# A change to a kernel

A Trainium2 kernel in raw Bass. Each change is traced through the code before it is run; then its result is given, and at the end why.

## The inputs

From the reference program:

~~~python
D_MODEL = 1024
BATCH = 1
SEQ = 512
DEPTH = 1
GRID_W = 64
CTX_LEN = 256
D_MIX = D_MODEL
GLA_WIDTH = D_MIX // 2
POOL_WIDTH = D_MIX - GLA_WIDTH
GLA_HEADS = 4
GLA_DV = GLA_WIDTH // GLA_HEADS
GLA_DK = GLA_DV // 2
GLA_QK = GLA_HEADS * GLA_DK
GATE_RANK = 16
GATE_NORMALIZER = 16.0
GLA_CHUNK = 64
POOL_GROUPS = 4
POOL_GC = POOL_WIDTH // POOL_GROUPS
POOL_WINDOWS = (2, 4, 8, 16)
N_EXPERTS = 32
TOP_K = 4
D_FF = D_MODEL
SWIGLU_LIMIT = 7.0
SWIGLU_ALPHA = 1.702
EXPERT_BLOCK = 128
N_MOD = 6
EPS = 1e-6
D_IN = 2 * GLA_QK + 2 * GLA_WIDTH + 2 * GATE_RANK + POOL_WIDTH
SPLIT_POINTS = (GLA_QK, 2 * GLA_QK, 2 * GLA_QK + GLA_WIDTH, 2 * GLA_QK + 2 * GLA_WIDTH,
                2 * GLA_QK + 2 * GLA_WIDTH + GATE_RANK, 2 * GLA_QK + 2 * GLA_WIDTH + 2 * GATE_RANK)
CHUNK = 64
D_MIX_2 = D_MODEL
N_GROUPS = 4
GW = D_MIX_2 // N_GROUPS
HEAD_DIM = 64
N_HEADS_GROUP = GW // HEAD_DIM
ATTN_LEFT_CHUNKS = 8
N_BAND = ATTN_LEFT_CHUNKS + 1
REL_CLIP = 256
NEG_INF = -1e30
def setup_inputs(seed=0):
    out = dict(first_inputs(seed))
    for name, value in second_inputs(seed + 1).items():
        if name != "x":
            out[name + "_2"] = value
    return out
def setup_inputs(seed=0):
    import zlib
    import numpy as np
    out = dict(_drawn_inputs(seed))
    spreads = {}
    factors = {'norm_mix_w': 3.553,
     'gla_norm_w': 6.421,
     'b_router': 20.713,
     'b_gu': 33.716,
     'b_down': 39.03,
     'attn_rel_bias_2': 2.909,
     'rwkv_w2_2': 4.448,
     'rwkv_a0_2': 2.799,
     'rwkv_ln_b_2': 5.35,
     'lru_ba_2': 64.0,
     'lru_bx_2': 41.637,
     'norm_mlp_w': 8.0}
    for name, (base, spread) in spreads.items():
        noise = np.random.default_rng([zlib.crc32(name.encode()), seed]).standard_normal(out[name].shape)
        drawn = base * np.exp(spread * noise) if base else spread * noise
        out[name] = __import__('jax').numpy.asarray(drawn.astype(out[name].dtype))
    for name, factor in factors.items():
        out[name] = (out[name] * factor).astype(out[name].dtype)
    return out
~~~

## The kernel

This version passes the check below. Parts that the changes do not touch are left out, as marked.

~~~python
from contextlib import ExitStack
import numpy as np
import concourse.bass as bass
from concourse import mybir
F32 = mybir.dt.float32
# ... lines 6 to 11 stand in the diff
P = 128
D = 1024
KD = D // P
T = 512
TT = T // P
CTX = 256
TC = T + CTX
NT = TC // P
CH = 64
# ... lines 21 to 24 left out
VEC = {}
# ... lines 26 to 33 left out
    VEC[_name] = NVEC
    NVEC += _rows
SLOTS = 6
# ... lines 37 to 41 left out
class Weights:
    def __init__(self, nc, top, k, a):
        self.buf = k.W
        self.jobs = []
        self.first = {}
        def add(name, views, words):
            self.first[name] = len(self.jobs)
            self.jobs += [(v, w) for v, w in zip(views, words)]
# ... lines 50 to 63 left out
        self.slot = [home(n) for n in range(len(self.jobs))]
        self.loaded = [top.enter_context(nc.semaphore(f"weights_loaded_{s}")) for s in range(SLOTS)]
        self.used = top.enter_context(nc.semaphore("weights_used"))
    def tile(self, n):
        kk, w = self.jobs[n][1]
        s = self.slot[n]
        return self.buf[:, s * SLOT:s * SLOT + kk * w].rearrange("p (k n) -> p k n", k=kk)
# ... lines 71 to 85 left out
class Kit:
# ... lines 87 to 90 left out
    def semaphore(self, name):
        self.count += 1
        self.taken.append(self.nc.alloc_semaphore(name=f"{name}_{self.count}"))
# ... lines 94 to 102 left out
    def link(ins):
        count[0] += 1
        ins.then_inc(sem, 1)
        eng.wait_ge(sem, count[0])
    return link
def scratch(k, slot, offset, *dims):
    lo = slot * SLOT + offset
    v = k.W[:, lo:lo + int(np.prod(dims))]
    if len(dims) == 1:
        return v
    names = "abcd"[:len(dims)]
    return v.rearrange(f"p ({' '.join(names)}) -> p {' '.join(names)}", **dict(zip(names, dims)))
PROJ_POOL, PROJ_K, PROJ_Q, PROJ_V, PROJ_G, PROJ_END = 0, 4, 8, 10, 16, 20
STATE_TILES = (4, 5, 0, 3, 1, 2)
# ... lines 117 to 123 stand in the diff
    with ExitStack() as st:
        sem = lambda n: k.semaphore(n)
        sb = lambda n, s, d=F32: st.enter_context(nc.sbuf_tensor(n, s, d))
        slot = [scratch(k, s, 0, KD, 512) for s in range(3)] + [scratch(k, 3, 2048, KD, 512)]
# ... lines 128 to 137 left out
        hT = hT_flat.rearrange("p (k t) -> p k t", k=KD)
# ... lines 139 to 141 left out
        S, S_ctx = k.turned[:, :].rearrange("p (n q c) -> p n q c", n=XCH, q=4), k.high[:, 0:1024].rearrange("p (s q c) -> p s q c", s=2, q=4)
# ... lines 143 to 148 left out
        kT_flat = kT[:].rearrange("p m t -> p (m t)")
# ... lines 150 to 155 left out
        junk, rows, rows2, brows = late[:, 0:D], late[0:2 * KD, D:D + P], late[:, D + P:D + 2 * P], late[0:48, D + 2 * P:D + 3 * P]
# ... lines 157 to 159 left out
        ms, rt = sb("ms", [P, NT]), sb("rt", [P, NT])
        oms = sb("o_ms", [P, TT, 4])
        strips = scratch(k, 4, 2048, 2, 4, KD, SUB)
        bias = scratch(k, 3, 0, 3 * D)[0:96, :]
        wr, wrs, shp = (late[:, 256 * i:256 * (i + 1)].rearrange("p (k e) -> p k e", k=KD) for i in range(3))
        ru, ones = late[:, 768:896], late[:, 896:1024]
# ... lines 166 to 188 stand in the diff
        x_in = [sem(f"x_in_{i}") for i in range(NT)]
        res_in = sem("residual_in")
        c_turn, c_cols, sig_done, narrow_done, v_turn, v_cols, v_zero, gk_zero = (sem(n) for n in ("c_turn", "c_cols", "sig_done", "narrow_done", "v_turn", "v_cols", "v_zero", "w_gk_zero"))
        sq, msd, sd, xnd, x_turn, x_out, vch, modx = (sem(n) for n in ("sq", "mean_sq", "sd", "xn_done", "x_turn", "x_out", "vch", "modulated"))
        mm, rowd, picked, turn, cold, halfd = (sem(n) for n in ("ada_mm", "ada_rows", "pick_ready", "ada_turn", "ada_cols", "mod_half"))
# ... lines 194 to 200 stand in the diff
        rc_in, wr_in, bias_in, rounded, rest, selw = (sem(n) for n in ("route_in", "w_router_in", "bias_in", "bias_rounded", "bias_rest", "sel_wide"))
        rsq, rsd, rrt, stripped = (sem(n) for n in ("r_sq", "r_sd", "r_rt", "xn_stripped"))
# ... lines 203 to 210 stand in the diff
        w_ada = lambda t: w_cols(a["w_ada"], ADA_COLUMNS[t] * 512, 512)
# ... lines 212 to 223 left out
        jobs = [(lambda kk, m=m: w_pool_in[:, kk, tile(m)], lambda kk: hT[:, kk, 0:T], T) for m in range(4)]
# ... lines 225 to 232 left out
        def _(sp):
            def load(s, src):
                sp.dma_start(slot[s], src).then_inc(slot_in[s], 16)
            for i in range(NT):
                src = a["x"][0, tile(i), :] if i < TT else a["ctx"][0, tile(i - TT), :]
# ... lines 238 to 252 left out
            load(2, w_cols(a["w_in"], *W_IN["g"]))
# ... lines 254 to 262 stand in the diff
            load(1, w_cols(a["w_out"], 0, 512))
# ... lines 264 to 287 left out
            for part in range(3):
                r = slice(32 * part, 32 * part + 32)
                sp.dma_start(bias[r, 0:2 * D], a["b_gu"][0]).then_inc(bias_in, 16)
                sp.dma_start(bias[r, 2 * D:3 * D], a["b_down"][0]).then_inc(bias_in, 16)
            for n in range(6, 8):
                ex.load(sp, n)
            sp.wait_ge(mixed, TT)
            ex.load(sp, 8)
# ... lines 296 to 302 stand in the diff
                ex.load(sp, n)
# ... lines 304 to 315 left out
            sp.wait_ge(idx_ready, 1)
            sp.wait_ge(tab, 1)
            ex.load(sp, 19)
# ... lines 319 to 325 stand in the diff
            for name, r in VEC_LIST[0:2]:
                act.dma_start(rows[VEC[name]:VEC[name] + r, :], a["vec_views"][name]).then_inc(c_in, 16)
            act.dma_start(k.ident[:], a["const_ident"]).then_inc(c_in, 16)
            for name, r in VEC_LIST[2::2]:
                act.dma_start(rows2[VEC[name]:VEC[name] + r, :], a["vec_views"][name]).then_inc(vec_in, 16)
            act.dma_start(brows, a["b_ada"].rearrange("o (r p) -> (o r) p", p=P)).then_inc(vec_in, 16)
            act.wait_ge(c_cols, 1)
            act.activation(sig[:], k.vec[:, 0:2 * KD], ACT.Sigmoid).then_inc(sig_done, 1)
            for i in range(NT):
                act.wait_ge(x_in[i], 16)
                act.activation(junk, xt[i], ACT.Square, accum_out=ms[:, i:i + 1]).then_inc(sq, 1)
# ... lines 337 to 393 left out
            def turned(i):
                act.wait_ge(mtr, i + 1)
                act.activation(mixT[:, 0:4, tile(i)], ps[2 + i % 2][:].rearrange("p (h t) -> p h t", h=4), ACT.Copy).then_inc(mev, 1)
# ... lines 397 to 487 left out
        def _(pe):
# ... lines 489 to 498 left out
            def spread(t):
                pe.wait_ge(rowd, t + 1)
                if 2 <= t < 4:
                    pe.wait_ge(cold, t - 1)
                elif t >= 4:
                    pe.wait_ge(cold, t)
                bank = spread_bank(t)
                if gate(t):
                    pe.wait_ge(picked, 5)
                    for q in range(4):
                        last = pe.matmul(bank[:, tile(q)], pick[:, q, :], modr[:, t % 2, :], start=True, stop=True)
                    last.then_inc(turn, 1)
                else:
                    pe.transpose(bank[:, 0:P], modr[:, t % 2, :], k.ident[:]).then_inc(turn, 1)
# ... lines 513 to 775 left out
# ... lines 776 to 790 stand in the diff
# ... lines 791 to 795 left out
            def col(t):
# ... lines 797 to 804 left out
                src = spread_bank(t)[:, 0:P].rearrange("p (q a r) -> p q a r", q=4, a=2)[:, :, :, 0]
# ... lines 806 to 812 left out
            def scale(i):
# ... lines 814 to 1044 left out
            link(dve.scalar_tensor_tensor(out=R, in0=tabf[:, 0:E_].rearrange("p (o e) -> p o e", o=1).to_broadcast([P, TT, E_]), scalar=float(SUB),
                                          in1=ps[5][:, 0:TT * E_].rearrange("p (i e) -> p i e", i=TT), op0=ALU.mult, op1=ALU.add))
            for i in range(TT):
# ... lines 1048 to 1079 stand in the diff
    upper = s < t
    ones64 = same.astype(np.float32) / CH
    gla = np.stack([same & (s <= t), same & (s >= t)], 1).astype(np.int32)
    s, u = s % CH, np.arange(CH)[None, :]
    inv = np.zeros((1, 4, T), np.float32)
    for q in range(4):
        wd = 2 << q
        lo, hi = wd // 2, wd - 1 - wd // 2
        cnt = lambda n: np.minimum(np.arange(n) + hi + 1, n) - np.maximum(np.arange(n) - lo, 0)
        inv[0, q] = (1.0 / (cnt(8)[:, None] * cnt(64)[None, :]).astype(np.float32)).reshape(T)
    return {
# ... lines 1091 to 1095 left out
        "const_hg_masks": np.stack([(s // (2 * l) == u // (2 * l)) & (s % (2 * l) < l) & (u % (2 * l) >= l) for l in (1, 2, 4, 8, 16, 32)], 1).astype(np.int32),
        "const_solve_masks": np.stack([(s // (2 * l) == u // (2 * l)) & (s % (2 * l) < l) & (u % (2 * l) >= l) for l in (1, 2, 4, 8, 16, 32)], 1).astype(np.float32),
        "const_eye64": (s == u).astype(np.float32),
# ... lines 1099 to 1107 stand in the diff
    k = Kit(nc)
    with ExitStack() as top:
        gsb = lambda n, s, d=F32: top.enter_context(nc.sbuf_tensor(n, s, d))
        k.W = gsb("W", [P, SLOTS * SLOT])
        k.ps = [top.enter_context(nc.psum_tensor(f"ps{i}", [P, 512], F32)) for i in range(8)]
        k.ident = gsb("ident", [P, P])
        k.vec = gsb("vec", [P, NVEC])
        k.modc = gsb("modc", [P, 4, KD, 2])
        k.gate_rows = gsb("gate_rows", [P, 2, D])
# ... lines 1117 to 1135 stand in the diff
            hT = k.turned[:, :].rearrange("p (k t) -> p k t", k=KD)
            phase_moe(nc, k, a, w, m, ex, hT)
            k.taken += ex.landed
        k.recycle_semaphores()
        second_block(nc, k, a, w, hT, out)
E_ = 32
TOPK = 4
SUB = 32
MAX_SUBS = 128
GU_CHUNKS = 8
CHUNKS = GU_CHUNKS + 4
CHUNK = 2048
FIRST_LAG = 5
HOMES = [("W", c) for c in (0, 1, 8, 10)] + [("H", 0), ("H", 1), ("T", 0), ("T", 1)] + [("W", c) for c in (11, 6, 7, 2, 3, 4, 5)] + [("H", 3), ("H", 4), ("H", 5), ("W", 9), ("H", 2), ("R", 0), ("R", 1)]
MOE_SLOTS = len(HOMES)
# ... lines 1151 to 1168 left out
def phase_moe(nc, k, a, w, m, ex, hT_all):
    ps = k.ps
    with ExitStack() as st:
        sem = lambda n: k.semaphore(n)
        sb = lambda n, s, d=F32: st.enter_context(nc.sbuf_tensor(n, s, d))
# ... lines 1174 to 1176 left out
        gate, sig, up, hid = (sb(n, [P, 256]) for n in ("gate", "sig", "up", "hidden"))
        hT = sb("hidden_turned", [P, KD, SUB])
        yb, g4 = sb("y_rows", [P, 256]), sb("gate_quarters", [P, 256])
        xs_2, hT_2, yb_2 = sb("x_modulated_2", [P, KD, SUB]), sb("hidden_turned_2", [P, KD, SUB]), k.gate_rows[:, 1, 0:256]
# ... lines 1181 to 1189 stand in the diff
        block = st.enter_context(nc.Block())
        gu_bank, down_bank, gu_bank_2, down_bank_2 = ps[0], ps[1], ps[2], ps[3]
        LAST = E_ - 1
# ... lines 1193 to 1198 left out
        def _(sp):
            sp.dma_start(k.gate_rows[:, 0, :], a["final_norm_w"].rearrange("(o d) -> o d", o=1).to_broadcast([P, D])).then_inc(gain_in, 16)
            for e in range(E_):
                subs = sp.value_load(m.table[0:1, e + 1:e + 2], min_val=2 * e + 2, max_val=MAX_SUBS - 2)
# ... lines 1203 to 1220 stand in the diff
            def gather(u):
                pool.tensor_copy(rows_idx[:], m.idx4[:, bass.ds(u, 1)]).then_inc(idx_set, 1)
                pool.wait_ge(idx_set, u + 1)
                pool.sem_inc(gathers, 1)
                pool.indirect_dma_start(xg[:], None, m.xn, bass.IndirectOffsetOnAxis(ap=rows_idx[:, 0:1], axis=0)).then_inc(x_in, 16)
            def next_gather(u):
# ... lines 1227 to 1241 stand in the diff
            last_but_one = pool.value_load(m.table[0:1, E_ + 2:E_ + 3], min_val=2 * LAST - 2, max_val=MAX_SUBS - 4)
            end = total(pool)
# ... lines 1244 to 1258 left out
            with pool.Fori(first, end, 2) as i:
                u = pool.snap(i)
                next_gather(u + 2)
# ... lines 1262 to 1270 stand in the diff
                pe.wait_ge(x_ready, u + 1)
                pe.wait_ge(gated, u + 1)
                pe.wait_ge(upd, u + 1)
                for kk in range(KD):
                    n = e * CHUNKS + kk
                    if fresh:
                        ex.wait(pe, n)
                    for j in range(4):
                        last = pe.matmul(gu_out(j), xs[:, kk, :], quarter(ex.view(n), j), start=kk == 0, stop=False)
                    last.then_inc(ex.read[kk], 1)
# ... lines 1281 to 1336 left out
            for e in range(E_):
                lo = pe.value_load(m.table[0:1, e:e + 1], min_val=2 * e, max_val=MAX_SUBS - 2)
                hi = pe.value_load(m.table[0:1, e + 1:e + 2], min_val=2 * e + 2, max_val=MAX_SUBS - 2)
# ... lines 1340 to 1357 left out
        def _(act):
# ... lines 1359 to 1362 left out
            end = total(act)
# ... lines 1364 to 1367 left out
        def _(dve):
# ... lines 1369 to 1383 left out
            def sub_block(u, after):
# ... lines 1385 to 1393 left out
                dve.tensor_tensor(hid[:].rearrange("p (c k x) -> p c x k", c=4, k=2), by_row(up), by_row(sig), ALU.mult).then_inc(hid_ready, 1)
                if after:
                    result(u - 1)
# ... lines 1397 to 1408 stand in the diff
                dve.tensor_scalar(up[:], bank[:, 256:512], SWIGLU_LIMIT, -SWIGLU_LIMIT, ALU.min, ALU.max).then_inc(upd, 1)
# ... lines 1410 to 1414 left out
                dve.tensor_tensor(hid[:].rearrange("p (c k x) -> p c x k", c=4, k=2), by_row(up), by_row(sig), ALU.mult).then_inc(hid_ready, 1)
                dve.wait_ge(hid_ready, u + 1)
# ... lines 1417 to 1427 stand in the diff
                u = dve.snap(i)
# ... lines 1429 to 1434 left out
            first = dve.value_load(m.table[0:1, LAST:LAST + 1], min_val=2 * LAST, max_val=MAX_SUBS - 2)
# ... lines 1436 to 1439 left out
            end = total(dve)
# ... lines 1441 to 1446 left out
                place_x(u + 3, xs_2)
# ... lines 1448 to 1487 stand in the diff
            link(dve.tensor_scalar(eps_v[:, i:i + 1], root[:, i, 0:1], EPS, None, ALU.mult))
            dve.tensor_scalar(root[:, i, 1:2], ms[:, i, 1:2], 1.0 / D, eps_v[:, i:i + 1], ALU.mult, ALU.add).then_inc(self.means, 1)
        def scales(i):
            dve.wait_ge(self.sd, i + 1)
            dve.reciprocal(root[:, i, :], root[:, i, :]).then_inc(self.rec, 1)
            dve.wait_ge(self.rec, i + 1)
# ... lines 1494 to 1514 stand in the diff
            pe.wait_ge(self.diags, i + 1)
            for s in range(2):
                for kk in range(4):
# ... lines 1518 to 1541 stand in the diff
# ... lines 1542 to 1546 left out
class Mix:
    def __init__(self, nc, k, stack, room, mixT, hT):
        sb = lambda n, s, d=F32: stack.enter_context(nc.sbuf_tensor(n, s, d))
# ... lines 1550 to 1553 left out
        self.lo = room[:, at + 20 * T:at + 21 * T]
# ... lines 1555 to 1571 left out
        self.kk, self.kksq, self.norm, self.be, self.bon = self.xd, M[1], M[0], M[0], Y[0]
# ... lines 1573 to 1582 left out
        self.LT, self.TT, self.Lak, self.T = (pairs(W(5, i)) for i in range(4))
# ... lines 1584 to 1589 left out
        self.Ark, self.vt, self.S = pairs(self.gd), tokens(self.fb), states(self.qb)
# ... lines 1591 to 1595 left out
def phase_mix_first(nc, k, a, w, hT, x):
    ps = k.ps
    L = w.first["in2"]
    jobs = []
    def feat(tile, col, dst):
        jobs.append((L + tile, lambda kk: w.tile(L + tile)[:, kk, col:col + P], lambda kk: hT[:, kk, :], T, dst))
    def tok(tile, col, dst):
        for i in range(TT):
            jobs.append((L + tile, lambda kk, i=i: hT[:, kk, i * P:(i + 1) * P], lambda kk: w.tile(L + tile)[:, kk, col:col + 256], 256, dst[:, i, :]))
# ... lines 1605 to 1609 left out
    for tile, col, dst in ((3, 256, x.r), (2, 0, x.k), (2, 256, x.v), (4, 0, x.fb), (5, 256, x.qb), (3, 0, x.gb)):
# ... lines 1611 to 1614 left out
    for col, dst in ((0, x.qa), (256, x.ka_att)):
        for m in range(2):
            feat(6, col + m * P, dst[:, m, :])
    XD, GD0, LO, GD1, R, K_, V_, FB, QB, GB, IB, VA, QA, END = 0, 2, 3, 4, 5, 7, 9, 11, 13, 15, 17, 21, 25, 29
    with ExitStack() as st:
        sem = lambda n: k.semaphore(n)
        sb = lambda n, s, d=F32: st.enter_context(nc.sbuf_tensor(n, s, d))
# ... lines 1622 to 1627 left out
        c_in, pj, ev = sem("c_in"), sem("proj_mm"), sem("proj_ev")
        vch = sem("vch")
# ... lines 1630 to 1632 left out
        lomix, lod, mm, lwd, ad, gd, sq, nmm, nsd, bon, bmm, cc, ee = (sem(n) for n in (
            "lo_mix", "lo_d", "low_mm", "lw_d", "a_d", "g_d", "kk_sq", "kk_mm", "kk_sd", "bon", "bon_mm", "c_d", "e_d"))
# ... lines 1635 to 2011 left out
    ps = k.ps
# ... lines 2013 to 2015 left out
        sem = lambda n: k.semaphore(n)
        sb = lambda n, s, d=F32: st.enter_context(nc.sbuf_tensor(n, s, d))
# ... lines 2018 to 2020 left out
        c_in, vch = sem("c_in"), sem("vch")
        tr, trd, pr, prd, rv, rvd = (sem(n) for n in ("p_tr", "p_trd", "p_pair", "p_paird", "p_rv", "p_rvd"))
# ... lines 2023 to 2025 left out
        pq, pqd, mn, mnd, rr, rrd, smm, tdd, sd, szero = (sem(n) for n in ("s_pq", "s_pqd", "s_mn", "s_mnd", "s_rr", "s_rrd", "s_mm", "s_td", "s_sd", "s_zero"))
        o, yc, yd, mean, cen, sqd, var, vard, root = (sem(n) for n in ("y_mm", "y_copy", "y_d", "y_mean", "y_cen", "y_sq", "y_var", "y_vard", "y_root"))
# ... lines 2028 to 2379 left out
            def add(l):
                for f in range(2):
                    if l < LV - 1:
                        dve.wait_ge(tz, 2 * (l - 1) + f + 1)
                        dve.wait_ge(td, 2 * (l - 1) + f + 1)
                        dve.tensor_tensor(half(x.T, f), half(x.T, f), cols(6 + f), ALU.add).then_inc(td, 1)
                    dve.wait_ge(zt, 2 * (l - 1) + f + 1)
                    dve.wait_ge(ttd, 2 * (l - 1) + f + 1)
                    dve.tensor_tensor(half(x.TT, f), half(x.TT, f), cols(4 + f), ALU.add).then_inc(ttd, 1)
# ... lines 2389 to 2496 left out
        sem = lambda n: k.semaphore(n + tag)
        sb = lambda n, s, d=F32: st.enter_context(nc.sbuf_tensor(n + tag, s, d))
        self.k, self.wrow = k, wrow
        self.w, self.tmp, self.junk = room
        self.ms, self.rt = sb("post_ms", [P, TT, 2]), sb("post_rt", [P, TT])
        self.w_in, self.sq, self.vch, self.summed, self.sd, self.done = (sem(n) for n in ("post_w_in", "post_sq", "post_vch", "post_sum", "post_sd", "post_done"))
# ... lines 2503 to 2531 left out
        sem = lambda n: k.semaphore(n)
        sb = lambda n, s, d=F32: st.enter_context(nc.sbuf_tensor(n, s, d))
        self.k, self.w, self.mixT, self.hT = k, w, mixT, hT
        self.xn, self.junk, post_room = room
        self.mm = sem("o2_mm")
        self.ms, self.rt = sb("n_ms_mlp", [P, TT, 2]), sb("n_rt_mlp", [P, TT])
        self.hsq, self.hsum, self.hroot, self.hrec, self.xnd, self.tr, self.ev = (sem(n) for n in (
            "n_sq_mlp", "n_sum_mlp", "n_root_mlp", "n_rec_mlp", "n_xn_mlp", "n_tr_mlp", "n_ev_mlp"))
# ... lines 2540 to 2543 left out
        for kk in self.EARLY:
# ... lines 2545 to 2552 left out
        for kk in self.LATE:
# ... lines 2554 to 2582 left out
        VR = VEC["norm_mlp_pre_2"]
# ... lines 2584 to 2609 left out
    ORDER = (1, 2, 5, 6, 7, 3, 4)
# ... lines 2611 to 2614 left out
        sem = lambda n: k.semaphore(n)
        sb = lambda n, s, d=F32: st.enter_context(nc.sbuf_tensor(n, s, d))
        self.k, self.w, self.hid, self.out2, self.L = k, w, hid, out2, w.first["mlp1"]
        self.t1, self.t2, self.t4 = scratch(k, 0, 3072, 4, 256), scratch(k, 1, 3072, 4, 256), sb("up_t4", [P, 4, 256])[:]
        self.U = k.gate_rows[:].rearrange("p b (c t) -> p b c t", c=4)
        self.product, self.kept, self.mixed, self.sqd, self.sform, self.tform = (sem(n) for n in ("up_product", "up_kept", "up_mixed", "up_squared", "up_sform", "up_tform"))
        self.lo, self.hi = lo, hi = slice(0, 256), slice(256, 512)
# ... lines 2622 to 2642 left out
        for kk in range(4):
# ... lines 2644 to 2691 left out
        lo, hi = self.lo, self.hi
# ... lines 2693 to 2728 left out
    ps = k.ps
# ... lines 2730 to 2736 left out
        sem = lambda n: k.semaphore(n)
        sb = lambda n, s, d=F32: st.enter_context(nc.sbuf_tensor(n, s, d))
# ... lines 2739 to 2742 left out
        gain = hT[:, 0:2, :]
        tmp, junk = hT[:, 2:4, :], hT[:, 4, :]
        u2, ms, rt = sb("down_u2", [P, 512]), sb("down_ms", [P, TT, 2]), sb("down_rt", [P, TT])
        formed, done, copied, mixd, out_done, gain_in = (sem(n) for n in ("down_formed", "down_done", "down_p1", "down_mixed", "out_done", "post_gain_in"))
        sq, summed, root, recd, scaled, added = (sem(n) for n in ("post_sq", "post_sum", "post_root", "post_rec", "post_scaled", "post_added"))
# ... lines 2748 to 2920 left out
~~~

## The check

Each version is built for the chip and then run in the instruction-level simulator with its race detector on. The run must end, and the outputs must be finite and agree with the reference within bounds. A version can fail by a data race, a semaphore race, a deadlock, NaN or inf, wrong values, a read of memory that it has not written, or a refusal by the build. The simulator fills memory that was never written with NaN and refuses most reads of bytes that still belong to an earlier tile.

## Change 1, to the kernel above

~~~diff
--- before.py
+++ after.py
@@ -6,6 +6,7 @@
 I32 = mybir.dt.int32
 U32 = mybir.dt.uint32
 BF16 = mybir.dt.bfloat16
+F16 = mybir.dt.float16
 ALU = mybir.AluOpType
 ACT = mybir.ActivationFunctionType
 AX_X = mybir.AxisListType.X
@@ -117,7 +118,7 @@
 ADA_COLUMNS = (0, 2, 1, 3, 6, 7, 8, 9, 4, 5, 10, 11)
 ADA_HOME = (0, 1, 2, 3) + (0,) * 8
 ADA_TURN = (1, 1, 1, 1) + tuple(range(2, 10))
-NO_TOKEN = 4 * T
+NO_ROW = 4 * T * 4
 POOL_STEPS = sum(6 + 2 * (q + 1) for q in range(4))
 def phase_first(nc, k, a, moe, ex):
     ps = k.ps
@@ -166,23 +167,19 @@
         hot = late[:, 1024:1536].rearrange("p (i q e) -> p i q e", i=TT, q=TOPK)
         logits, M, R = (late[:, 1536 + P * i:1536 + P * (i + 1)].rearrange("p (i e) -> p i e", i=TT) for i in range(3))
         prod = kT_flat[:, 0:512].rearrange("p (i q e) -> p i q e", i=TT, q=TOPK)
-        lo_rows, lo_w = (k.gate_rows[:, 0, 512 * i:512 * (i + 1)].rearrange("p (j l) -> p j l", l=SUB) for i in range(2))
-        hi_hot = kT_flat.rearrange("p (b n) -> p b n", b=12)
-        hi_late = sb("hi_late", [P, 4, MAX_SUBS])
-        iota, tok4, eps = sb("iota", [P, MAX_SUBS]), sb("token_rows", [P, TT]), sb("eps", [P, 1])
+        lo_rows = k.gate_rows[:, 0, 0:256].bitcast(F16).rearrange("p (j l) -> p j l", l=SUB)
+        hi_hot = kT_flat[:, 0:1024].bitcast(F16).rearrange("p (j n) -> p j n", n=MAX_SUBS)
+        iota, y_of, eps = sb("iota", [P, MAX_SUBS]), sb("result_rows", [P, TT * TOPK]), sb("eps", [P, 1])
         br, base, shw, before = sb("b_router_sb", [P, E_]), sb("logit_base", [P, E_]), sb("shift_w", [P, E_]), sb("M_before", [P, 2, E_])
         selc = sb("sel_cols", [96, E_])
         r_ms, r_rt = sb("r_ms", [P, TT]), sb("r_rt", [P, TT])
         vals, idx, idxf = sb("vals", [P, TT, 8]), sb("idx", [P, TT, 8], U32), sb("idxf", [P, TT, 8])
         gaps, ssum, destf = sb("ex", [P, TT, TOPK]), sb("ssum", [P, TT]), sb("destf", [P, TT * TOPK])
         nb, nbi = sb("nb", [P, E_]), sb("nb_int", [P, E_], I32)
+        dest_i = sb("dest", [P, TT * TOPK], I32)
         dlo, dhi = (sb(n, [P, TT * TOPK], I32) for n in ("dest_lo", "dest_hi"))
         dlof, dhif = (sb(n, [P, TT * TOPK]) for n in ("dest_lo_f", "dest_hi_f"))
         tabf, one_row = sb("tabf", [P, E_ + 3]), sb("one_row", [P, E_])
-        row_off = sb("row_offsets", [P, TT * TOPK])
-        route_w = sb("route_w", [P, TT, TOPK])
-        dest = sb("dest", [P, TT * TOPK], I32)[:]
-        hi_of = lambda j: hi_hot[:, j, :] if j < 12 else hi_late[:, j - 12, :]
         c_in, vec_in, vec_in_2, gk_in, const_in, r_in, pool_in, v_in, inv_in, bg_in = (sem(n) for n in (
             "c_in", "vec_in", "vec_in_2", "w_gk_in", "const_in", "w_r_in", "w_pool_in", "w_v_in", "pool_inv_in", "b_gate_in"))
         slot_in = [sem(f"slot_in_{s}") for s in range(4)]
@@ -194,7 +191,7 @@
         r_mm, r_out, pj, ev_v, ev_a, sgd, gmul, gsc = (sem(n) for n in ("r_mm", "r_out", "proj_mm", "proj_ev_v", "proj_ev_a", "g_sig", "g_mul", "g_scaled"))
         gk_mm, z_a, z_v, ach, e_ready, scan_ready, cum_done, dl, dm, ee, feat = (sem(n) for n in (
             "gk_mm", "z_a", "z_v", "ach", "e_ready", "scan_ready", "cum_done", "d_last", "d_mid", "exp_done", "feat_done"))
-        pch, zeroed, zero_out = (sem(n) for n in ("pch", "zeroed", "no_token_rows_out"))
+        pch, zeroed = sem("pch"), sem("zeroed")
         tr, kdone, u, sdone, sc, masked, summed = (sem(n) for n in ("kd_tr", "kd_done", "u", "s_done", "scores", "masked", "a_sum"))
         o, osq, osum, oroot, mixed, mtr, mev = (sem(n) for n in ("o", "o_sq", "o_sum", "o_root", "mixed", "mix_turn", "mix_ev"))
         pmm, pev, omm, oev, res = (sem(n) for n in ("pool_mm", "pool_ev", "out_mm", "out_ev", "res"))
@@ -203,8 +200,9 @@
         xm = [sem(f"xn_out_{b}") for b in range(2)]
         h_out = sem("residual_out")
         wrd, base_mm, based, tr_x, xev_a, xev_v, lg, lgd, hots, cnt = (sem(n) for n in ("w_router_ready", "base_mm", "base_done", "x_turned", "x_ev_a", "x_ev_v", "lg", "lg_read", "hots", "rank_mm"))
-        gapd, exd, tab, lod, hid, slot_mm, slot_w = (sem(n) for n in ("gaps", "ex_done", "table_done", "lo_hot", "hi_hot", "slot_mm", "slot_w_mm"))
-        idx_ready, slot_w_ready = sem("idx_ready"), sem("slot_w_ready")
+        gapd, exd, tab, lod, hid, slot_mm = (sem(n) for n in ("gaps", "ex_done", "table_done", "lo_hot", "hi_hot", "slot_mm"))
+        idx_ready, y_idx_ready = sem("idx_ready"), sem("y_idx_ready")
+        no_part = sb("no_part", [P, MAX_SUBS], I32)
         block = st.enter_context(nc.Block())
         gate = lambda t: ADA_COLUMNS[t] // 2 in (2, 5)
         w_cols = lambda w, c, n: w[0].rearrange("(k p) n -> p k n", p=P)[:, :, c:c + n]
@@ -254,9 +252,7 @@
             for t in range(5, 9):
                 sp.wait_ge(mm, t)
                 load(0, w_ada(t))
-            for rows_of in (moe.xn, moe.h):
-                sp.dma_start(rows_of[NO_TOKEN:NO_TOKEN + P, :], a["const_zero"].to_broadcast([P, D // 4])).then_inc(zero_out, 16)
-            for dst, src in ((iota[:], a["const_iota"].to_broadcast([P, MAX_SUBS])), (tok4[:], a["const_tokens"]), (moe.no_row[:], a["const_no_row"]),
+            for dst, src in ((iota[:], a["const_iota"].to_broadcast([P, MAX_SUBS])), (y_of[:], a["const_result_rows"]), (moe.no_row[:], a["const_no_row"]),
                              (br[:], a["b_router"].to_broadcast([P, E_])), (selc[:], a["const_sel"])):
                 sp.dma_start(dst, src).then_inc(rc_in, 16)
             sp.wait_ge(pj, PROJ_V)
@@ -296,7 +292,7 @@
             def store(i):
                 sp.wait_ge(stripped, i + 1)
                 sp.dma_start(moe.xn[i * 4 * P:(i + 1) * 4 * P, :].rearrange("(t q) c -> t (q c)", q=4), strips[:, i % 2].rearrange("p q k c -> p (q k c)")).then_inc(xm[i % 2], 16)
-                sp.dma_start(moe.h[i * 4 * P:(i + 1) * 4 * P, :].rearrange("(t q) c -> t (q c)", q=4), k.h[:, i, :]).then_inc(h_out, 16)
+                sp.dma_start(moe.h[tile(i), :], k.h[:, i, :]).then_inc(h_out, 16)
             store(0)
             sp.wait_ge(rounded, 4)
             for n in range(9, 11):
@@ -319,7 +315,6 @@
             sp.wait_ge(h_out, 16 * TT)
             ex.load(sp, 20)
             ex.load(sp, 21)
-            sp.wait_ge(zero_out, 32)
         @block.scalar
         def _(act):
             link = linker(act, ach)
@@ -776,15 +771,10 @@
             rank(3)
             pe.wait_ge(lod, 1)
             for j in range(TT * TOPK):
-                pe.wait_ge(hid, j // 8 + 1 if j < 12 else 3)
+                pe.wait_ge(hid, j // 8 + 1)
                 for q in range(4):
-                    last = pe.matmul(ps[2][SUB * q:SUB * (q + 1), 0:MAX_SUBS], lo_rows[:, j, :], hi_of(j), start=j == 0, stop=j == TT * TOPK - 1)
+                    last = pe.matmul(ps[2][SUB * q:SUB * (q + 1), 0:MAX_SUBS], lo_rows[:, j, :], hi_hot[:, j, :], start=j == 0, stop=j == TT * TOPK - 1)
             last.then_inc(slot_mm, 1)
-            pe.wait_ge(lod, 2)
-            for j in range(TT * TOPK):
-                for q in range(4):
-                    last = pe.matmul(ps[3][SUB * q:SUB * (q + 1), 0:MAX_SUBS], lo_w[:, j, :], hi_of(j), start=j == 0, stop=j == TT * TOPK - 1)
-            last.then_inc(slot_w, 1)
         @block.vector
         def _(dve):
             link = linker(dve, vch)
@@ -1048,32 +1038,31 @@
                 last = dve.tensor_tensor(prod[:, i, :, :], hot[:, i, :, :], R[:, i:i + 1, :].to_broadcast([P, TOPK, E_]), ALU.mult)
             link(last)
             link(dve.tensor_reduce(destf[:], prod.rearrange("p i q e -> p (i q) e"), AX_X, ALU.add))
+            dest = dest_i[:]
             link(dve.tensor_copy(dest, destf[:]))
             dve.tensor_scalar(dhi[:], dest, 5, None, ALU.arith_shift_right)
             link(dve.tensor_scalar(dlo[:], dest, SUB - 1, None, ALU.bitwise_and))
             dve.tensor_copy(dhif[:], dhi[:])
             link(dve.tensor_copy(dlof[:], dlo[:]))
             spread = lambda t, n: t.rearrange("p (j o) -> p j o", o=1).to_broadcast([P, t.shape[1], n])
-            dve.scalar_tensor_tensor(out=row_off[:].rearrange("p (i q) -> p i q", i=TT), in0=dlof[:].rearrange("p (i q) -> p i q", i=TT), scalar=-4.0,
-                                     in1=tok4[:].rearrange("p (i o) -> p i o", o=1).to_broadcast([P, TT, TOPK]), op0=ALU.mult, op1=ALU.add)
-            link(dve.tensor_tensor(lo_w, iota[:, 0:SUB].rearrange("p (o l) -> p o l", o=1).to_broadcast([P, TT * TOPK, SUB]), spread(dlof[:], SUB), ALU.is_equal))
-            dve.tensor_tensor(lo_rows, lo_w, spread(row_off[:], SUB), ALU.mult).then_inc(lod, 1)
-            for lo, hi, hot_rows in ((0, 8, hi_hot[:, 0:8, :]), (8, 12, hi_hot[:, 8:12, :]), (12, 16, hi_late[:])):
-                dve.tensor_tensor(hot_rows, iota[:].rearrange("p (o n) -> p o n", o=1).to_broadcast([P, hi - lo, MAX_SUBS]), spread(dhif[:, lo:hi], MAX_SUBS), ALU.is_equal).then_inc(hid, 1)
+            link(dve.tensor_tensor(lo_rows, iota[:, 0:SUB].rearrange("p (o l) -> p o l", o=1).to_broadcast([P, TT * TOPK, SUB]), spread(dlof[:], SUB), ALU.is_equal))
+            dve.tensor_tensor(lo_rows, lo_rows, spread(y_of[:], SUB), ALU.mult).then_inc(lod, 1)
+            for js in (slice(0, 8), slice(8, 16)):
+                dve.tensor_tensor(hi_hot[:, js, :], iota[:].rearrange("p (o n) -> p o n", o=1).to_broadcast([P, 8, MAX_SUBS]), spread(dhif[:, js], MAX_SUBS), ALU.is_equal).then_inc(hid, 1)
             dve.tensor_tensor(gaps[:], vals[:, :, 0:TOPK], vals[:, :, 0:1].to_broadcast([P, TT, TOPK]), ALU.subtract).then_inc(gapd, 1)
             dve.tensor_scalar(tabf[:, E_ + 1:E_ + 2], tabf[:, E_ - 1:E_], -1.0, None, ALU.add)
             link(dve.tensor_scalar(tabf[:, E_ + 2:E_ + 3], tabf[:, E_ - 1:E_], -2.0, None, ALU.add))
             dve.tensor_copy(moe.table[:], tabf[0:1, :]).then_inc(tab, 1)
+            dve.wait_ge(slot_mm, 1)
+            link(dve.tensor_scalar(moe.y_idx[:, 0:MAX_SUBS], ps[2][:, 0:MAX_SUBS], moe.no_row[:, 0:1], None, ALU.add))
+            dve.tensor_scalar(moe.idx4[:, 0:MAX_SUBS], moe.y_idx[:, 0:MAX_SUBS], 4 * T - 1, None, ALU.bitwise_and).then_inc(idx_ready, 1)
+            link(dve.tensor_scalar(no_part[:], moe.y_idx[:, 0:MAX_SUBS], NO_ROW, moe.no_row[:, 1:2], ALU.is_ge, ALU.mult))
+            dve.tensor_tensor(moe.y_idx[:, 0:MAX_SUBS], moe.y_idx[:, 0:MAX_SUBS], no_part[:], ALU.add).then_inc(y_idx_ready, 1)
+            dve.wait_ge(y_idx_ready, 1)
             dve.wait_ge(exd, 1)
             link(dve.tensor_reduce(ssum[:], gaps[:], AX_X, ALU.add))
             link(dve.reciprocal(ssum[:], ssum[:]))
-            link(dve.tensor_tensor(route_w[:], gaps[:], ssum[:].rearrange("p (i o) -> p i o", o=1).to_broadcast([P, TT, TOPK]), ALU.mult))
-            dve.tensor_tensor(lo_w, lo_w, spread(route_w[:].rearrange("p i q -> p (i q)"), SUB), ALU.mult).then_inc(lod, 1)
-            dve.wait_ge(slot_mm, 1)
-            dve.tensor_scalar(moe.idx4[:, 0:MAX_SUBS], ps[2][:, 0:MAX_SUBS], moe.no_row[:, 0:1], None, ALU.add).then_inc(idx_ready, 1)
-            dve.wait_ge(slot_w, 1)
-            dve.tensor_copy(moe.slot_w[:, 0:MAX_SUBS], ps[3][:, 0:MAX_SUBS]).then_inc(slot_w_ready, 1)
-            dve.wait_ge(slot_w_ready, 1)
+            link(dve.tensor_tensor(moe.weights[:], gaps[:], ssum[:].rearrange("p (i o) -> p i o", o=1).to_broadcast([P, TT, TOPK]), ALU.mult))
 def constants():
     s, t = np.arange(P)[:, None], np.arange(P)[None, :]
     same = (s // CH) == (t // CH)
@@ -1099,9 +1088,8 @@
         "const_tri64": np.stack([s < u, s <= u], 1).astype(np.float32),
         "const_upper": upper.astype(np.float32),
         "const_iota": np.arange(MAX_SUBS, dtype=np.float32)[None, :],
-        "const_tokens": 4.0 * (np.arange(P)[:, None] + P * np.arange(TT)[None, :]).astype(np.float32) - NO_TOKEN,
-        "const_zero": np.zeros((1, D // 4), np.float32),
-        "const_no_row": (NO_TOKEN + 4 * (np.arange(P)[:, None] % SUB) + np.arange(P)[:, None] // SUB).astype(np.float32),
+        "const_result_rows": (4.0 * (np.arange(P)[:, None, None] + P * np.arange(TT)[None, :, None]) + 4 * T * np.arange(TOPK) - NO_ROW).astype(np.float32).reshape(P, TT * TOPK),
+        "const_no_row": np.stack([NO_ROW + np.arange(P) // SUB, 4 * (np.arange(P) % SUB)], 1).astype(np.float32),
         "const_sel": (np.arange(96)[:, None] % E_ == np.arange(E_)[None, :]).astype(np.float32),
     }
 def program(nc, a, out):
@@ -1117,19 +1105,21 @@
         w = Weights(nc, top, k, a)
         k.h = gsb("h", [P, TT, D])
         k.turned = gsb("turned_rows", [P, KD * T])
+        k.y = nc.dram_tensor("moe_y", (NO_ROW + P, D // 4), F32).ap()
         with ExitStack() as moe:
             sb = lambda n, s, d=F32: moe.enter_context(nc.sbuf_tensor(n, s, d))
             k.high = sb("W_high", [P, HIGH_CHUNKS * CHUNK])
             m = Names()
-            m.xn = nc.dram_tensor("moe_xn", (NO_TOKEN + P, 256), F32).ap()
-            m.h = nc.dram_tensor("moe_h", (NO_TOKEN + P, 256), F32).ap()
+            m.xn = nc.dram_tensor("moe_xn", (T * 4, 256), F32).ap()
+            m.y = k.y
+            m.h = nc.dram_tensor("moe_h", (T, D), F32).ap()
             m.table = sb("sub_table", [1, E_ + 3], I32)
-            m.slot_w = sb("slot_w", [P, MAX_SUBS + 2])
+            m.weights = sb("route_w", [P, TT, TOPK])
             m.parts = sb("bias_and_sel", [P, 3 * D // 2 + E_ * SUB // 2])
             m.bias = m.parts[0:96, 0:3 * D // 2].bitcast(BF16)
             m.sel = m.parts[0:96, 3 * D // 2:].bitcast(BF16)
-            m.no_row = sb("no_token_row", [P, 1])
-            m.idx4 = sb("slot_rows", [P, MAX_SUBS + 2], I32)
+            m.no_row = sb("no_row", [P, 2])
+            m.idx4, m.y_idx = sb("slot_rows", [P, MAX_SUBS + 2], I32), sb("slot_results", [P, MAX_SUBS + 2], I32)
             ex = Experts(nc, k, a)
             phase_first(nc, k, a, m, ex)
             k.recycle_semaphores()
@@ -1181,9 +1171,10 @@
         idx_set, x_in, x_turn, x_scaled, x_ready = (sem(n) for n in ("idx_set", "x_rows_in", "x_turn", "x_scaled", "x_ready"))
         gu_done, gated, upd, sigd, prod, hid_ready, h_ready = (sem(n) for n in ("gu_done", "gated", "up_done", "sig_done", "prod", "hid_ready", "h_ready"))
         gathers, scatters = sem("gathers"), sem("scatters")
-        down_done, y_ready, y_added, y_out, g4_ready = (sem(n) for n in ("down_done", "y_ready", "y_rows_added", "y_out", "gate_quarters"))
+        down_done, y_ready, y_out, g4_ready = (sem(n) for n in ("down_done", "y_ready", "y_rows_out", "gate_quarters"))
         to_idx = sb("to_idx", [P, 1], I32)
         to_set = sem("to_idx_set")
+        w_one = sb("first_signal", [1, 1])
         gain_in = sem("final_gain_in")
         ex.read = [sem(f"chunk_read_{c}") for c in range(CHUNKS)]
         combine = Combine(nc, k, st, w, m, hT_all, hid)
@@ -1203,18 +1194,21 @@
                 for n in range(e * CHUNKS + MOE_SLOTS, min((e + 1) * CHUNKS + MOE_SLOTS, E_ * CHUNKS)):
                     sp.wait_ge(ex.read[(n - MOE_SLOTS) % CHUNKS], subs)
                     ex.load(sp, n)
-                if e >= E_ - 2:
+                if e == E_ - 1:
+                    for p in (MOE_SLOTS - 2, MOE_SLOTS - 1):
+                        last = max(q for q in range(E_ * CHUNKS) if q % MOE_SLOTS == p)
+                        sp.wait_ge(ex.read[last % CHUNKS], subs)
+                    combine.load_h(sp)
                     for c in (0, 1):
                         n = w.first["in2"] + c
                         homes = [HOMES.index(("W", 2 * w.slot[n] + i)) for i in range(2)]
-                        lasts = sorted(max(q for q in range(E_ * CHUNKS) if q % MOE_SLOTS == p) for p in homes)
-                        if lasts[1] // CHUNKS == e:
-                            for last in lasts:
+                        for last in sorted(max(q for q in range(E_ * CHUNKS) if q % MOE_SLOTS == p) for p in homes):
+                            if last // CHUNKS == e:
                                 sp.wait_ge(ex.read[last % CHUNKS], subs)
-                            sp.dma_start(w.tile(n), w.jobs[n][0]).then_inc(w.loaded[w.slot[n]], 16)
+                        sp.dma_start(w.tile(n), w.jobs[n][0]).then_inc(w.loaded[w.slot[n]], 16)
+            sp.wait_ge(gain_in, 16)
             end = total(sp)
-            sp.wait_ge(y_out, end + 1)
-            sp.wait_ge(gain_in, 16)
+            sp.wait_ge(y_out, end * 16 + 16)
             combine.sync(sp)
         @block.gpsimd
         def _(pool):
@@ -1227,15 +1221,14 @@
                 pool.wait_ge(x_in, u * 16)
                 pool.wait_ge(x_turn, u)
                 gather(u)
-            def scatter(u, held=yb):
-                pool.tensor_copy(to_idx[:], m.idx4[:, bass.ds(u, 1)]).then_inc(to_set, 1)
+            def scatter(u, held=yb[:]):
+                pool.tensor_copy(to_idx[:], m.y_idx[:, bass.ds(u, 1)]).then_inc(to_set, 1)
                 pool.wait_ge(to_set, u + 1)
                 pool.wait_ge(y_ready, u + 2)
+                pool.wait_ge(y_out, u * 16 + 16)
                 pool.sem_inc(scatters, 1)
-                pool.indirect_dma_start(m.h, bass.IndirectOffsetOnAxis(ap=to_idx[:, 0:1], axis=0), held[:] if held is yb else held, None, compute_op=ALU.add).then_inc(y_added, 16)
-                pool.wait_ge(y_added, u * 16 + 16)
-                pool.sem_inc(y_out, 1)
-            pool.sem_inc(y_out, 1)
+                pool.indirect_dma_start(m.y, bass.IndirectOffsetOnAxis(ap=to_idx[:, 0:1], axis=0), held, None).then_inc(y_out, 16)
+            pool.dma_start(w_one[:], a["const_no_row"][0:1, 0:1]).then_inc(y_out, 16)
             gather(0)
             start = pool.value_load(m.table[0:1, 1:2], min_val=2, max_val=T // SUB)
             first = pool.value_load(m.table[0:1, LAST:LAST + 1], min_val=2 * LAST, max_val=MAX_SUBS - 2)
@@ -1262,9 +1255,8 @@
                 scatter(u)
                 scatter(u + 1, yb_2)
                 next_gather(u + 3)
+            combine.gpsimd(pool)
             pool.wait_ge(x_in, end * 16 + 32)
-            pool.sem_inc(gathers, 1)
-            combine.gpsimd(pool)
         @block.tensor
         def _(pe):
             def gate_up(e, u, fresh):
@@ -1397,12 +1389,10 @@
                 dve.wait_ge(hid_ready, u + 1)
                 dve.wait_ge(y_ready, u + 1)
                 dve.transpose(hT[:].rearrange("p k t -> p (k t)"), hid[:]).then_inc(h_ready, 1)
-            def weighted(u, rows, bank):
-                dve.scalar_tensor_tensor(out=rows, in0=bank[:, 0:256], scalar=m.slot_w[:, bass.ds(u, 1)], in1=g4[:], op0=ALU.mult, op1=ALU.mult).then_inc(y_ready, 1)
             def result(u):
-                dve.wait_ge(y_out, u + 1)
+                dve.wait_ge(y_out, u * 16 + 16)
                 dve.wait_ge(down_done, u + 1)
-                weighted(u, yb[:], down_bank)
+                dve.tensor_tensor(yb[:], down_bank[:, 0:256], g4[:], ALU.mult).then_inc(y_ready, 1)
             def hidden(first, u, bank, turned):
                 dve.wait_ge(gu_done, u + 1)
                 dve.tensor_scalar(gate[:], bank[:, 0:256], SWIGLU_LIMIT, None, ALU.min).then_inc(gated, 1)
@@ -1417,11 +1407,11 @@
                 dve.wait_ge(y_ready, first + 1)
                 dve.transpose(turned[:].rearrange("p k t -> p (k t)"), hid[:]).then_inc(h_ready, 1)
             def results(u):
-                dve.wait_ge(y_out, u + 1)
+                dve.wait_ge(y_out, u * 16 + 16)
                 dve.wait_ge(down_done, u + 1)
-                weighted(u, yb[:], down_bank)
+                dve.tensor_tensor(yb[:], down_bank[:, 0:256], g4[:], ALU.mult).then_inc(y_ready, 1)
                 dve.wait_ge(down_done, u + 2)
-                weighted(u + 1, yb_2, down_bank_2)
+                dve.tensor_tensor(yb_2, down_bank_2[:, 0:256], g4[:], ALU.mult).then_inc(y_ready, 1)
             place_x(0)
             start = dve.value_load(m.table[0:1, 1:2], min_val=2, max_val=MAX_SUBS - 2)
             with dve.Fori(0, start, 2) as i:
@@ -1448,40 +1438,66 @@
             dve.wait_ge(gain_in, 16)
             combine.vector(dve)
 class Combine:
+    ORDER = (3, 2, 4, 5)
     def __init__(self, nc, k, st, w, m, hT, spare):
         sem = lambda n: k.semaphore(n)
         sb = lambda n, s, d=F32: st.enter_context(nc.sbuf_tensor(n, s, d))
         self.k, self.w, self.m, self.hT = k, w, m, hT
-        self.gained = k.high[:, 6 * D:(6 + TT) * D].rearrange("p (i n) -> p i n", i=TT)
-        self.fw, self.junk = k.gate_rows[:, 0, :], k.high[:, 11 * D:12 * D]
+        self.rows = [scratch(k, w.slot[w.first["in2"] + c], 0, TOPK, D) for c in self.ORDER]
+        self.gained = k.high[:, 0:TT * D].rearrange("p (i n) -> p i n", i=TT)
+        self.fw, self.junk = k.gate_rows[:, 0, :], k.high[:, TT * D:(TT + 1) * D]
         self.ms, self.root, self.eps_v = sb("c_ms", [P, TT, 2]), sb("c_root", [P, TT, 2]), sb("c_eps_v", [P, TT])
         self.diag = spare[:].rearrange("p (b n) -> p b n", b=2)
         self.h_in = [sem(f"h_back_{i}") for i in range(TT)]
-        self.gain, self.vch, self.sq, self.means, self.sd, self.rec, self.diags, self.tr, self.ev, self.kept, self.kept_a = (sem(n) for n in (
-            "gained", "vch", "c_sq", "c_means", "c_sd", "c_rec", "c_diags", "c_tr", "c_ev", "x_kept", "x_kept_a"))
+        self.got = [[sem(f"got_{i}_{q}") for q in range(TOPK)] for i in range(TT)]
+        self.added, self.gain_p, self.gain_v, self.vch, self.sq, self.means, self.sd, self.rec, self.diags, self.tr, self.ev_a, self.ev_v, self.kept_p, self.kept_a = (sem(n) for n in (
+            "added", "gained_p", "gained_v", "vch", "c_sq", "c_means", "c_sd", "c_rec", "c_diags", "c_tr", "c_ev_a", "c_ev_v", "x_kept_p", "x_kept_a"))
+    def load_h(self, sp):
+        for i in range(TT):
+            sp.dma_start(self.k.h[:, i, :], self.m.h[i * P:(i + 1) * P, :]).then_inc(self.h_in[i], 16)
     def sync(self, sp):
-        k, m, w = self.k, self.m, self.w
+        w, m = self.w, self.m
         for i in range(TT):
-            sp.dma_start(k.h[:, i, :], m.h[i * 4 * P:(i + 1) * 4 * P, :].rearrange("(t q) c -> t (q c)", q=4)).then_inc(self.h_in[i], 16)
-        for c in (3, 2, 4, 5):
+            for q in range(TOPK):
+                lo = q * 4 * T + i * 4 * P
+                sp.dma_start(self.rows[i][:, q, :], m.y[lo:lo + 4 * P, :].rearrange("(t q) c -> t (q c)", q=4)).then_inc(self.got[i][q], 16)
+        for i, c in enumerate(self.ORDER):
             n = w.first["in2"] + c
+            sp.wait_ge(self.added, TOPK * (i + 1))
             sp.dma_start(w.tile(n), w.jobs[n][0]).then_inc(w.loaded[w.slot[n]], 16)
+    def gain(self, i):
+        return self.gained[:, i, :], self.k.h[:, i, :], self.fw
     def keep(self, i):
         return self.k.h[:, i, :], self.gained[:, i, :], self.root[:, i, 0:1]
     def gpsimd(self, pool):
-        for i in range(TT - 1):
+        def gained(i):
+            pool.wait_ge(self.added, TOPK * (i + 1))
+            out, h, fw = self.gain(i)
+            pool.tensor_tensor(out, h, fw, ALU.mult).then_inc(self.gain_p, 1)
+        def keep(i):
             pool.wait_ge(self.rec, i + 1)
             pool.wait_ge(self.sq, 2 * i + 2)
-            h, gained, root = self.keep(i)
-            pool.tensor_scalar(h, gained, root, None, ALU.mult).then_inc(self.kept, 1)
-        pool.wait_ge(self.kept, TT - 1)
+            pool.wait_ge(self.gain_p, i + 1)
+            out, gained, root = self.keep(i)
+            pool.tensor_scalar(out, gained, root, None, ALU.mult).then_inc(self.kept_p, 1)
+        gained(0)
+        gained(1)
+        keep(0)
+        gained(2)
+        keep(1)
+        keep(2)
+        pool.wait_ge(self.kept_p, TT - 1)
     def vector(self, dve):
-        k, hT = self.k, self.hT
+        k, m, hT = self.k, self.m, self.hT
         ps, ms, root, eps_v, VR = k.ps, self.ms, self.root, self.eps_v, VEC["norm_mix_pre_2"]
         link = linker(dve, self.vch)
-        def gained(i):
-            dve.wait_ge(self.h_in[i], 16)
-            dve.tensor_tensor(self.gained[:, i, :], k.h[:, i, :], self.fw, ALU.mult).then_inc(self.gain, 1)
+        def add(i, q):
+            dve.wait_ge(self.got[i][q], 16)
+            if q:
+                dve.wait_ge(self.added, i * TOPK + q)
+            else:
+                dve.wait_ge(self.h_in[i], 16)
+            dve.scalar_tensor_tensor(out=k.h[:, i, :], in0=self.rows[i][:, q, :], scalar=m.weights[:, i, q:q + 1], in1=k.h[:, i, :], op0=ALU.mult, op1=ALU.add).then_inc(self.added, 1)
         def mean(i):
             dve.wait_ge(self.sq, 2 * i + 2)
             link(dve.tensor_scalar(root[:, i, 0:1], ms[:, i, 0:1], 1.0 / D, EPS, ALU.mult, ALU.add))
@@ -1494,21 +1510,23 @@
             if i >= 2:
                 dve.wait_ge(self.tr, 2 * (i - 1))
             dve.tensor_scalar(self.diag[:, i % 2, :], k.ident[:], root[:, i, 1:2], None, ALU.mult).then_inc(self.diags, 1)
-        def turned(i):
-            for s in range(2):
-                dve.wait_ge(self.tr, 2 * i + s + 1)
-                pre = k.vec[:, VR + 4 * s:VR + 4 * s + 4].rearrange("p (q o) -> p q o", o=1).to_broadcast([P, 4, P])
-                dve.tensor_tensor(hT[:, 4 * s:4 * s + 4, i * P:(i + 1) * P], ps[2 * i + s][:].rearrange("p (q t) -> p q t", q=4), pre, ALU.mult).then_inc(self.ev, 1)
-        gained(0)
         for i in range(TT):
-            if i + 1 < TT:
-                gained(i + 1)
-            mean(i)
-            scales(i)
-            if i:
-                turned(i - 1)
-        turned(TT - 1)
-        dve.wait_ge(self.ev, 2 * TT)
+            for q in range(TOPK):
+                if i and q == 3:
+                    mean(i - 1)
+                add(i, q)
+            if i and i < TT - 1:
+                scales(i - 1)
+        dve.wait_ge(self.added, TT * TOPK)
+        out, h, fw = self.gain(TT - 1)
+        dve.tensor_tensor(out, h, fw, ALU.mult).then_inc(self.gain_v, 1)
+        scales(TT - 2)
+        mean(TT - 1)
+        scales(TT - 1)
+        dve.wait_ge(self.tr, 2 * TT)
+        pre = k.vec[:, VR + 4:VR + 8].rearrange("p (q o) -> p q o", o=1).to_broadcast([P, 4, P])
+        dve.tensor_tensor(hT[:, 4:8, (TT - 1) * P:TT * P], ps[7][:].rearrange("p (q t) -> p q t", q=4), pre, ALU.mult).then_inc(self.ev_v, 1)
+        dve.wait_ge(self.ev_v, 1)
     def tensor(self, pe):
         ps, tile = self.k.ps, lambda i: slice(i * P, (i + 1) * P)
         for i in range(TT):
@@ -1518,24 +1536,38 @@
                     last = pe.matmul(ps[2 * i + s][:, tile(kk)], self.gained[:, i, tile(4 * s + kk)], self.diag[:, i % 2, :], start=True, stop=True)
                 last.then_inc(self.tr, 1)
     def scalar(self, act):
-        k, ms, root = self.k, self.ms, self.root
+        k, ms, root, hT = self.k, self.ms, self.root, self.hT
+        ps, VR, tile = k.ps, VEC["norm_mix_pre_2"], lambda i: slice(i * P, (i + 1) * P)
         def squares(i):
-            act.wait_ge(self.h_in[i], 16)
+            act.wait_ge(self.added, TOPK * (i + 1))
             act.activation(self.junk, k.h[:, i, :], ACT.Square, accum_out=ms[:, i, 0:1]).then_inc(self.sq, 1)
             act.wait_ge(self.sq, 2 * i + 1)
-            act.wait_ge(self.gain, i + 1)
+            if i < TT - 1:
+                act.wait_ge(self.gain_p, i + 1)
+            else:
+                act.wait_ge(self.gain_v, 1)
             act.activation(self.junk, self.gained[:, i, :], ACT.Square, accum_out=ms[:, i, 1:2]).then_inc(self.sq, 1)
             act.wait_ge(self.sq, 2 * i + 2)
         def roots(i):
             act.wait_ge(self.means, i + 1)
             act.activation(root[:, i, :], root[:, i, :], ACT.Sqrt).then_inc(self.sd, 1)
+        def turned(i):
+            for s in range(2 if i < TT - 1 else 1):
+                act.wait_ge(self.tr, 2 * i + s + 1)
+                for kk in range(4 * s, 4 * s + 4):
+                    last = act.activation(hT[:, kk, tile(i)], ps[2 * i + s][:, tile(kk % 4)], ACT.Copy, scale=k.vec[:, VR + kk:VR + kk + 1])
+                last.then_inc(self.ev_a, 1)
         for i in range(TT):
             squares(i)
             roots(i)
+            if i < TT - 1:
+                turned(i)
+        turned(TT - 1)
+        out, gained, scale = self.keep(TT - 1)
         act.wait_ge(self.rec, TT)
-        h, gained, root = self.keep(TT - 1)
-        act.activation(h, gained, ACT.Copy, scale=root).then_inc(self.kept_a, 1)
+        act.activation(out, gained, ACT.Copy, scale=scale).then_inc(self.kept_a, 1)
         act.wait_ge(self.kept_a, 1)
+        act.wait_ge(self.ev_a, 2 * TT - 1)
 RW_HD = 64
 HG_LEVELS = (1, 2, 4, 8, 16, 32)
 def by_chunk(t):
~~~

### Trace

1. Hunks in order.
- F16 added; `NO_TOKEN` becomes `NO_ROW` = 4·512·4 = 8192.
- Routing scratch: `lo_rows` and `hi_hot` become fp16 views in `gate_rows` and `kT_flat`; `lo_w`, `hi_late`, `row_off` and local `route_w` go; `y_of`, `dest_i`, `no_part` come.
- Semaphores `zero_out`, `slot_w`, `slot_w_ready` go; `y_idx_ready` comes.
- SP: zero-row stores go; `tok4` load becomes `y_of`; `moe.h` is stored as [T, D].
- PE: the second slot matmul into `ps[3]` goes.
- DVE: `y_idx`, `idx4`, `no_part` and `weights` are formed.
- `program`: DRAM `moe_y`; tiles `weights`, `y_idx`, a two-column `no_row`.
- `phase_moe`: `y_out` now counts in 16s; a plain scatter goes to `m.y`; early `load_h`; `gathers` loses its last increment.
- `Combine`: rewritten over DVE, GpSimd, ACT and SP.

2. Does fp16 hold the row numbers? `y_of` = 4t + 2048q − 8192, from −8192 to −4, all multiples of 4. Fp16 spacing is 4 in 4096..8192 and finer below, so each is exact. Products with 0/1 accumulate in fp32 PSUM. Sizes: 16·32 fp16 = 256 words, 16·128 fp16 = 1024 words. The old `hi_hot` took 12·128 = 1536 words of `kT_flat`, so the view fits. `prod` overlaps words 0:512, but its reduce is linked before `hi_hot` is written.

3. PE waits: `hid` gets two increments; j = 0 needs 1, j = 8 needs 2, j = 15 needs 2. `lod` gets 1 and PE waits 1. The removed `lod` 2 goes with its wait. Each quadrant q starts at j = 0; the Trainium skill's PSUM page scopes that clear to bank × written quadrants, so the four groups in `ps[2]` are independent.

4. Indices. A filled slot: `ps[2]` + 8192 + p//32 = 2048q + 4t + quarter, below 8192; `& 2047` gives 4t + quarter. An empty slot: 8192 + quarter, masked to quarter, a valid `xn` row; `no_part` adds 4·(p % 32), so destinations 8192..8319 are distinct and fit `NO_ROW + P`. The first `y_idx` write is linked before its readers; the linked `no_part` stands before the in-place add. Columns 128 and 129 of `idx4` are filled, if at all, in lines left out, as before; `y_idx` is read only for u below `end`.

5. `rc_in` still gets five DMAs. `const_no_row` is [128, 2] and `const_result_rows` [128, 16], matching the tiles. Space in `phase_first` shrinks: `hi_late` alone was 2048 bytes against 512 for `no_part`. Waits on `zero_out` are removed with the stores.

6. `y_out`. The `w_one` DMA gives 16. `result(0)` waits 16; `scatter(0)` waits `y_ready` 2 and `y_out` 16, then adds 16. `scatter(u)` issues only at 16u + 16, so two scatters never share the counter in flight. `results(u)` waits 16u + 16 before writing `yb` and `yb_2`, by which time scatter u−1 has landed. SP's last wait, 16·end + 16, is the full count.

7. `to_idx`. `pool.tensor_copy(to_idx[:], ...)` now precedes `pool.wait_ge(y_out, u * 16 + 16)`. The old `scatter` ended with a completion wait, so is the overwrite ordered after the previous scatter's index read? In `scatter(u)`, `scatter(u + 1, yb_2)` nothing waits between the first DMA and the second copy. The indices are read by the Q7 cores that build SWDGE descriptors, on this same queue. The skill's GPSIMD page says consecutive Pool instructions are no barrier between cores, so cores 2–7 could overwrite partitions that cores 0 and 1 still read. Whether the detector dates the index read to issue or to DMA completion is not shown. This stays open as a possible race.

8. `gathers`. The increment after `x_in` reaches `end * 16 + 32` is gone. Any waiter on `gathers` would stand in lines left out. Gathers 0..`end`+1 still give `end` + 2; a waiter for `end` + 3 would hang, but none is printed.

9. `load_h`. Slots 20 and 21 are last used by jobs 372 and 373, chunks 0 and 1 of expert 31. SP waits both reads at `subs`, the total, before overwriting `k.h`. For tiles c = 0, 1 only lasts in expert 31 are waited. W slots 1 and 2 have lasts 363..366, all in expert 30; the waits on 372 and 373 at the full total cover them, since PE matmuls complete in order. W slot 3 (362 and 383) is first reused in `combine.sync`, behind the full `y_out` count. Slot 4 (370, 376) is first reused in `combine.sync`, behind the full `y_out` count.

10. `sync`: `lo` = 2048q + 512i, 512 rows viewed as [128, 1024], into `rows[i][:, q, :]`. Four W slots of 4096 words; all PE work precedes `y_out`'s end. The refill of slot i waits `added` 4(i + 1), after its last DVE read. `gained` and `junk` take words 0:5120 of `k.high`, whose expert chunks are finished likewise.

11. Combine liveness by hand. DVE adds 0–3, adds tile 1 up to q = 2, then `mean(0)` waits `sq` 2: ACT needs `added` 4 and `gain_p` 1, from Pool's `gained(0)`. `scales(0)` follows `add(1, 3)`; ACT has done `roots(0)`. PE then sets `tr` 2 and ACT's `turned(0)` runs. `mean(1)` needs `sq` 4 and `gain_p` 2, given before Pool's `keep(0)`, which needs only `rec` 1. `mean(2)` needs `gain_p` 3: `gained(2)` follows `keep(0)`. At the end, `gain_v` precedes `scales(2)`, which frees `turned(2)`; then `squares(3)`, `mean(3)`, `scales(3)`. `tr` reaches 8, `ev_a` 2+2+2+1 = 7 = `2 * TT - 1`. No cycle.

12. Combine races. `fw`: DVE waits `gain_in` before its first `added`, so Pool and ACT inherit it. `keep` writes `k.h` after `sq` 2i+2, past ACT's reads. PE reads `gained` only after `diags`, which descends from `gain_p` or `gain_v` through `sq`. In the last tile ACT reads `ps[6]` and DVE `ps[7]`: different banks. GpSimd operands are all SBUF. The 14 semaphore targets match 14 names, and the method `gain` is not shadowed.

13. Values: `y` carries the gate quarters `g4`, and `add` applies the route weight, so the sum equals the old scatter-add. Every row 0..8191 belongs to one token's pick and is written before SP reads it.

14. Weighing: the open places are the `to_idx` overwrite (a possible data race) and any unseen `gathers` waiter (a possible hang); neither is certain. The riskiest new access otherwise is `load_h` over live expert chunks, closed by `sp.wait_ge(ex.read[last % CHUNKS], subs)`. The forecast is a pass, with a data race next.

Verdict before the run: it passes the check (chance of passing: 69 in 100).

### Result

The version failed with a data race.

~~~text
RaceCondition: Single-core race (core 0)
WRITE(to_idx) without proper synchronization with prior op READ(to_idx) that updates y_rows_out_131 to 32, but this WRITE only waited on y_rows_out_131 >= 16 since its last clear or decrement (16 increments before that are not counted).
Prior Instruction I-3578 :  PL DMACopy out=[dt.float32@moe_y_set:[[256, 8320], [1, 256]]] in=[dt.float32@y_rows_set:[[256, 128], [1, 256]], dt.int32@to_idx_set:[[1, 128], [1, 1]], R[Pool_last_index_3576]] queue=qPoolDynamic mode=Copy oob_is_err=True cce_op=AluOpType.bypass single_packet=False ant_dge_precooked=False  update:S[y_rows_out_131]+=16
Current Instruction I-3579 :  PL TensorCopy out=[dt.int32@to_idx_set:[[1, 128], [1, 1]]] in=[dt.int32@slot_results_set:R[Pool_tmp_3582][[130, 128], [1, 1]]]  update:S[to_idx_set_133]++1
~~~

## Why change 1 failed

Another version passed the same check. Against the failing version:

~~~diff
--- before.py
+++ after.py
@@ -1222,10 +1222,10 @@
                 pool.wait_ge(x_turn, u)
                 gather(u)
             def scatter(u, held=yb[:]):
+                pool.wait_ge(y_out, u * 16 + 16)
                 pool.tensor_copy(to_idx[:], m.y_idx[:, bass.ds(u, 1)]).then_inc(to_set, 1)
                 pool.wait_ge(to_set, u + 1)
                 pool.wait_ge(y_ready, u + 2)
-                pool.wait_ge(y_out, u * 16 + 16)
                 pool.sem_inc(scatters, 1)
                 pool.indirect_dma_start(m.y, bass.IndirectOffsetOnAxis(ap=to_idx[:, 0:1], axis=0), held, None).then_inc(y_out, 16)
             pool.dma_start(w_one[:], a["const_no_row"][0:1, 0:1]).then_inc(y_out, 16)
~~~

The message pairs I-3578, the indirect DMA of one `scatter`, with I-3579, the next `pool.tensor_copy(to_idx[:], ...)`. The DMA reads `to_idx` and raises `y_out` to 32 on completion. The start DMA of `w_one` gives 16 and `scatter(0)` gives the second 16, so by the count the DMA is likely that of u = 0 and the copy that of u = 1. In `scatter(1)` the wait for 32, `pool.wait_ge(y_out, u * 16 + 16)`, stands after the copy. Before it, Pool had waited only for 16.

The message shows it for this pair: against the later write by a compute instruction, the indirect DMA's read of its index tile counts as open, since its completion increment has not been waited for. The old `scatter` waited on `pool.wait_ge(y_added, u * 16 + 16)` after its DMA, which protected the same copy in the next call.

The repair puts the wait first, so `scatter(u)` overwrites `to_idx` only after scatter u−1 has landed. That is a cure, since full completion covers the index read.

On a chip, the GPSIMD page of the Trainium skill says consecutive Pool instructions are no barrier between Q7 cores, and the DMA page has a pair of cores building the descriptors. Another core could replace indices still being read, but no page states when they are read, so harm is unclear; not run.

The trace in hindsight. Step 7 quoted the right copy and the moved wait, found nothing between the two scatters, then left it open: "Whether the detector dates the index read to issue or to DMA completion is not shown." Step 14 still forecast a pass. The printed code pointed to the safe reading without proving it: the kept `next_gather` waits `x_in` at `u * 16` before `gather(u)` rewrites `rows_idx`, and the removed `pool.wait_ge(y_added, u * 16 + 16)` did the same for `to_idx`. An unordered overwrite with no closing line should have been the forecast.

Step 6 said "`scatter(u)` issues only at 16u + 16", which is true of the DMA but not of the copy in front of it.

Step 8's count holds: `gather(0)` and the later gathers to `end` + 1 make `end` + 2, as the `x_in` wait of `end * 16 + 32` shows, and the passing version keeps that removal, so its possible hang is not a fault in this check.

To carry over. When a change moves a DMA's completion wait from the end of a helper into its next call, check that it still precedes every rewrite of that DMA's operands, the index tile of an indirect DMA included.
